# Gated-delta mixer tail: where the last head's output gate is stored, and when the residual halves are loaded during the early output projection

A Trainium2 kernel in Tile, reviewed for correctness before it was run.

## The reference

~~~python
import math
import jax, jax.numpy as jnp
from jax import lax
import numpy as np
D_MODEL = 1024
BATCH = 1
SEQ = 512
DEPTH = 2
N_MIXERS = 2
CHUNK = 64
A_HEADS = 8
A_DK = 128
A_DV = 128
A_CONV = 5
A_W = A_HEADS * A_DK
A_VW = A_HEADS * A_DV
A_CONV_CH = 2 * A_W + A_VW
A_IN = 2 * A_W + 2 * A_VW + 4 * A_HEADS
B_HEADS = 4
B_DK = 128
B_DV = 256
B_RANK = 16
B_TAU = 16.0
B_KW = B_HEADS * B_DK
B_VW = B_HEADS * B_DV
B_IN = 2 * B_KW + 2 * B_VW + 2 * B_RANK
D_FF = 4 * D_MODEL
DEEPNORM_ALPHA = (2 * DEPTH) ** 0.25
DEEPNORM_BETA = (8 * DEPTH) ** -0.25
LN_EPS = 1e-5
RMS_EPS = 1e-6
N_A_LAYERS = (DEPTH + 1) // 2
N_B_LAYERS = DEPTH // 2
kernel_name = "hybrid_gdn_gla_deepnorm_encoder"
F32 = jnp.float32
def _layernorm(x, g, b):
    xf = x.astype(F32)
    mu = jnp.mean(xf, axis=-1, keepdims=True)
    xc = xf - mu
    var = jnp.mean(xc * xc, axis=-1, keepdims=True)
    return (xc * lax.rsqrt(var + LN_EPS) * g.astype(F32) + b.astype(F32)).astype(x.dtype)
def _rmsnorm(x, g):
    return x * lax.rsqrt(jnp.mean(x * x, axis=-1, keepdims=True) + RMS_EPS) * g.astype(F32)
def _l2norm(x):
    return x * lax.rsqrt(jnp.sum(x * x, axis=-1, keepdims=True) + 1e-6)
def _flip(t):
    return jnp.flip(t, axis=2)
def _depthwise_conv(u, w):
    k = w.shape[0]
    return lax.conv_general_dilated(
        u, w[:, None, :], window_strides=(1,), padding=[(k // 2, k // 2)],
        dimension_numbers=("NWC", "WIO", "NWC"), feature_group_count=u.shape[-1])
def _gated_delta_chunked(q, k, v, beta, g):
    bn, h, s, dk = q.shape
    dv = v.shape[-1]
    n = s // CHUNK
    q = q.reshape(bn, h, n, CHUNK, dk)
    k = k.reshape(bn, h, n, CHUNK, dk)
    v = v.reshape(bn, h, n, CHUNK, dv)
    beta = beta.reshape(bn, h, n, CHUNK)
    gc = jnp.cumsum(g.reshape(bn, h, n, CHUNK), axis=-1)
    causal = jnp.tril(jnp.ones((CHUNK, CHUNK), bool))
    strict = jnp.tril(jnp.ones((CHUNK, CHUNK), bool), -1)
    decay_mat = jnp.exp(jnp.where(causal, gc[..., :, None] - gc[..., None, :], -jnp.inf))
    kb = k * beta[..., None]
    a_mat = jnp.where(strict, jnp.einsum('bhncd,bhnsd->bhncs', kb, k) * decay_mat, 0.0)
    lhs = a_mat + jnp.eye(CHUNK, dtype=F32)
    rhs = jnp.concatenate([v * beta[..., None], kb * jnp.exp(gc)[..., None]], axis=-1)
    sol = lax.linalg.triangular_solve(lhs, rhs, left_side=True, lower=True, unit_diagonal=True)
    u, w = sol[..., :dv], sol[..., dv:]
    qk = jnp.einsum('bhncd,bhnsd->bhncs', q, k) * decay_mat
    q_dec = q * jnp.exp(gc)[..., None]
    k_dec = k * jnp.exp(gc[..., -1:] - gc)[..., None]
    g_last = jnp.exp(gc[..., -1])
    xs = tuple(jnp.moveaxis(t, 2, 0) for t in (qk, q_dec, k_dec, u, w, g_last))
    def step(state, inp):
        qk_c, qd_c, kd_c, u_c, w_c, gl_c = inp
        v_new = u_c - jnp.einsum('bhcd,bhde->bhce', w_c, state)
        o = jnp.einsum('bhcd,bhde->bhce', qd_c, state) + jnp.einsum('bhcs,bhse->bhce', qk_c, v_new)
        state = state * gl_c[..., None, None] + jnp.einsum('bhcd,bhce->bhde', kd_c, v_new)
        return state, o
    s0 = jnp.zeros((bn, h, dk, dv), F32)
    _, o = lax.scan(step, s0, xs)
    return jnp.moveaxis(o, 0, 2).reshape(bn, h, s, dv)
def _gla_chunked(q, k, v, log_a):
    bn, h, s, dk = q.shape
    dv = v.shape[-1]
    n = s // CHUNK
    def to_chunks(t):
        return jnp.moveaxis(t.reshape(bn, h, n, CHUNK, t.shape[-1]), 2, 0)
    qc, kc, vc = to_chunks(q), to_chunks(k), to_chunks(v)
    bc = jnp.cumsum(to_chunks(log_a), axis=3)
    causal = jnp.tril(jnp.ones((CHUNK, CHUNK), bool))[:, :, None]
    def step(state, inp):
        q_c, k_c, v_c, b_c = inp
        dec = jnp.exp(jnp.where(causal, b_c[:, :, :, None, :] - b_c[:, :, None, :, :], -jnp.inf))
        scores = jnp.einsum('bhid,bhjd,bhijd->bhij', q_c, k_c, dec)
        o = jnp.einsum('bhid,bhde->bhie', q_c * jnp.exp(b_c), state) + jnp.einsum('bhij,bhje->bhie', scores, v_c)
        b_last = b_c[:, :, -1:, :]
        state = jnp.exp(b_last[:, :, 0, :])[..., None] * state + jnp.einsum(
            'bhjd,bhje->bhde', k_c * jnp.exp(b_last - b_c), v_c)
        return state, o
    s0 = jnp.zeros((bn, h, dk, dv), F32)
    _, o = lax.scan(step, s0, (qc, kc, vc, bc))
    return jnp.moveaxis(o, 0, 2).reshape(bn, h, s, dv)
def _mixer_gdn(h, w_in, conv_w, a_log, dt_bias, norm_g, w_out):
    bn, s, _ = h.shape
    proj = jnp.matmul(h, w_in).astype(F32)
    qkv = jax.nn.silu(_depthwise_conv(proj[..., :A_CONV_CH], conv_w.astype(F32)))
    z = proj[..., A_CONV_CH:A_CONV_CH + A_VW]
    ba = proj[..., A_CONV_CH + A_VW:].reshape(bn, s, 2, 2, A_HEADS)
    def heads(t, d):
        return t.reshape(bn, s, A_HEADS, d).transpose(0, 2, 1, 3)
    q = _l2norm(heads(qkv[..., :A_W], A_DK)) * (A_DK ** -0.5)
    k = _l2norm(heads(qkv[..., A_W:2 * A_W], A_DK))
    v = heads(qkv[..., 2 * A_W:], A_DV)
    beta = jax.nn.sigmoid(ba[:, :, 0]).transpose(2, 0, 3, 1)
    g = (-jnp.exp(a_log.astype(F32)) * jax.nn.softplus(ba[:, :, 1] + dt_bias.astype(F32))).transpose(2, 0, 3, 1)
    o_f = _gated_delta_chunked(q, k, v, beta[0], g[0])
    o_b = _flip(_gated_delta_chunked(_flip(q), _flip(k), _flip(v), _flip(beta[1]), _flip(g[1])))
    o = (o_f + o_b).transpose(0, 2, 1, 3)
    o = _rmsnorm(o, norm_g) * jax.nn.silu(z.reshape(bn, s, A_HEADS, A_DV))
    return jnp.matmul(o.reshape(bn, s, A_VW).astype(w_out.dtype), w_out)
def _mixer_gla(h, w_in, gate_w2, gate_b, norm_g, w_out):
    bn, s, _ = h.shape
    proj = jnp.matmul(h, w_in).astype(F32)
    def heads(t, d):
        return t.reshape(bn, s, B_HEADS, d).transpose(0, 2, 1, 3)
    q = heads(proj[..., :B_KW], B_DK) * (B_DK ** -0.5)
    k = heads(proj[..., B_KW:2 * B_KW], B_DK)
    v = heads(proj[..., 2 * B_KW:2 * B_KW + B_VW], B_DV)
    r = proj[..., 2 * B_KW + B_VW:2 * B_KW + 2 * B_VW]
    gl = proj[..., 2 * B_KW + 2 * B_VW:].reshape(bn, s, 2, B_RANK)
    gate_logit = jnp.einsum('bsnr,nrk->nbsk', gl, gate_w2.astype(F32)) + gate_b.astype(F32)[:, None, None, :]
    log_a = (jax.nn.log_sigmoid(gate_logit) / B_TAU).reshape(2, bn, s, B_HEADS, B_DK).transpose(0, 1, 3, 2, 4)
    o_f = _gla_chunked(q, k, v, log_a[0])
    o_b = _flip(_gla_chunked(_flip(q), _flip(k), _flip(v), _flip(log_a[1])))
    o = (o_f + o_b).transpose(0, 2, 1, 3)
    o = _rmsnorm(o, norm_g) * jax.nn.silu(r.reshape(bn, s, B_HEADS, B_DV))
    return jnp.matmul(o.reshape(bn, s, B_VW).astype(w_out.dtype), w_out)
def _sq_relu_mlp(h, w1, w2):
    a = jax.nn.relu(jnp.matmul(h, w1))
    return jnp.matmul(a * a, w2)
def setup_inputs(seed: int = 0) -> dict:
    key = jax.random.key(seed)
    ks = jax.random.split(key, 20)
    nrm = jax.random.normal
    x = nrm(ks[0], (BATCH, SEQ, D_MODEL), F32)
    a_w_in = nrm(ks[1], (N_A_LAYERS, D_MODEL, A_IN), F32) * D_MODEL ** -0.5
    a_conv = nrm(ks[2], (N_A_LAYERS, A_CONV, A_CONV_CH), F32) * A_CONV ** -0.5
    a_alog = jnp.log(jax.random.uniform(ks[3], (N_A_LAYERS, 2, A_HEADS), F32, 1.0, 16.0))
    dt = jnp.exp(jax.random.uniform(ks[4], (N_A_LAYERS, 2, A_HEADS), F32, math.log(1e-3), math.log(1e-1)))
    a_dt_bias = dt + jnp.log(-jnp.expm1(-dt))
    a_norm_g = 1.0 + 0.02 * nrm(ks[5], (N_A_LAYERS, A_DV), F32)
    a_w_out = nrm(ks[6], (N_A_LAYERS, A_VW, D_MODEL), F32) * (A_VW ** -0.5 * DEEPNORM_BETA)
    b_w_in = nrm(ks[7], (N_B_LAYERS, D_MODEL, B_IN), F32) * D_MODEL ** -0.5
    b_gate_w2 = nrm(ks[8], (N_B_LAYERS, 2, B_RANK, B_KW), F32) * B_RANK ** -0.5
    b_gate_b = 0.1 * nrm(ks[9], (N_B_LAYERS, 2, B_KW), F32)
    b_norm_g = 1.0 + 0.02 * nrm(ks[10], (N_B_LAYERS, B_DV), F32)
    b_w_out = nrm(ks[11], (N_B_LAYERS, B_VW, D_MODEL), F32) * (B_VW ** -0.5 * DEEPNORM_BETA)
    ln1_g = 1.0 + 0.02 * nrm(ks[12], (DEPTH, D_MODEL), F32)
    ln1_b = 0.02 * nrm(ks[13], (DEPTH, D_MODEL), F32)
    mlp_w1 = nrm(ks[14], (DEPTH, D_MODEL, D_FF), F32) * D_MODEL ** -0.5
    mlp_w2 = nrm(ks[15], (DEPTH, D_FF, D_MODEL), F32) * (D_FF ** -0.5 * DEEPNORM_BETA)
    ln2_g = 1.0 + 0.02 * nrm(ks[16], (DEPTH, D_MODEL), F32)
    ln2_b = 0.02 * nrm(ks[17], (DEPTH, D_MODEL), F32)
    return {"x": x, "a_w_in": a_w_in, "a_conv": a_conv, "a_alog": a_alog, "a_dt_bias": a_dt_bias,
            "a_norm_g": a_norm_g, "a_w_out": a_w_out, "b_w_in": b_w_in, "b_gate_w2": b_gate_w2,
            "b_gate_b": b_gate_b, "b_norm_g": b_norm_g, "b_w_out": b_w_out, "ln1_g": ln1_g,
            "ln1_b": ln1_b, "mlp_w1": mlp_w1, "mlp_w2": mlp_w2, "ln2_g": ln2_g, "ln2_b": ln2_b}
def reference(x, a_w_in, a_conv, a_alog, a_dt_bias, a_norm_g, a_w_out, b_w_in, b_gate_w2,
              b_gate_b, b_norm_g, b_w_out, ln1_g, ln1_b, mlp_w1, mlp_w2, ln2_g, ln2_b):
    for i in range(DEPTH):
        j = i // N_MIXERS
        if i % N_MIXERS == 0:
            m = _mixer_gdn(x, a_w_in[j], a_conv[j], a_alog[j], a_dt_bias[j], a_norm_g[j], a_w_out[j])
        else:
            m = _mixer_gla(x, b_w_in[j], b_gate_w2[j], b_gate_b[j], b_norm_g[j], b_w_out[j])
        x = _layernorm(DEEPNORM_ALPHA * x + m.astype(x.dtype), ln1_g[i], ln1_b[i])
        x = _layernorm(DEEPNORM_ALPHA * x + _sq_relu_mlp(x, mlp_w1[i], mlp_w2[i]).astype(x.dtype), ln2_g[i], ln2_b[i])
    return x
_drawn_inputs = setup_inputs
def setup_inputs(seed=0):
    import zlib
    import numpy as np
    out = dict(_drawn_inputs(seed))
    spreads = {}
    factors = {'a_norm_g': 8.0, 'b_gate_b': 6.308, 'b_norm_g': 8.0}
    for name, (base, spread) in spreads.items():
        noise = np.random.default_rng([zlib.crc32(name.encode()), seed]).standard_normal(out[name].shape)
        drawn = base * np.exp(spread * noise) if base else spread * noise
        out[name] = __import__('jax').numpy.asarray(drawn.astype(out[name].dtype))
    for name, factor in factors.items():
        out[name] = (out[name] * factor).astype(out[name].dtype)
    return out
~~~

## The kernel before

This version deadlocked:

~~~text
DeadlockException: Deadlock detected!
Tile z_4798 (needed by I-4799, InstDMACopy from kernel.py::37) is waiting for a slot of tag 'sil' of pool 'gdn' (bufs=3); all of that tag's slots are held by sil_3379, sil_4008, sil_4414.
Tile wst_5636 (needed by I-5637, InstDMACopy from kernel.py::37) is waiting for a slot of tag 'wst' (without tag= or offset=, a tile's tag is its name) of pool 'wst' (bufs=3); all of that tag's slots are held by wst_5099, wst_5105, wst_5111.
Tile wh_5101 (needed by I-5103, InstTensorCopy from kernel.py::72) is waiting for a slot of tag 'wh' (without tag= or offset=, a tile's tag is its name) of pool 'whl' (bufs=3); all of that tag's slots are held by wh_4805, wh_4811, wh_4817.
Tile lnp_5622 (needed by I-5623, InstDMACopy from kernel.py::137) is waiting for a slot of tag 'ath' of pool 'gdn' (bufs=1); all of that tag's slots are held by ath_4903.
Tile lnp_5624 (needed by I-5625, InstDMACopy from kernel.py::137) is waiting for a slot of tag 'atl' of pool 'gdn' (bufs=1); all of that tag's slots are held by atl_4904.
Tile oa_5030 (needed by I-5031, InstMatmult from kernel.py::85) is waiting for a slot of tag 'pj' of pool 'pspj' (bufs=3); all of that tag's slots are held by oa_4821, oa_4891, oa_4971.
If the tiles on a line above must be live at the same time, raise bufs= for their tag or give some of them another tag.
  line 1254, in kernel: with tile.TileContext(nc) as tc:
~~~

Parts that the change does not touch are left out, as marked.

~~~python
import contextlib
import math
import numpy as np
import concourse.bass as bass
from concourse import mybir
from concourse.masks import make_identity
F32 = mybir.dt.float32
F32R = mybir.dt.float32r
BF16 = mybir.dt.bfloat16
F16 = mybir.dt.float16
AF = mybir.ActivationFunctionType
ALU = mybir.AluOpType
AX = mybir.AxisListType
PSUM = bass.MemoryType.PSUM
P = 128
S = 512
D = 1024
KT = D // P
NT = S // P
FF = 4096
ALPHA = 4.0 ** 0.25
LN_EPS = 1e-5
RMS_EPS = 1e-6
class Ctx:
    def __init__(self, tc, nc, pools):
        self.tc, self.nc = tc, nc
        self.const, self.big, self.wst, self.whl, self.small = pools
        nc_ = nc
        self.ident = self.const.tile([P, P], F32, name="ident")
# ... lines 30 to 41 left out
    def in_order(self, engine):
# ... lines 43 to 47 left out
        for i in list(traced[start:]):
            if i.engine == engine:
                if prev is not None:
                    self.tc.add_manual_dep(
# ... lines 52 to 55 left out
    def banks(self, **bufs):
        with contextlib.ExitStack() as es:
            self.psum = {tag: es.enter_context(self.tc.tile_pool(name="ps" + tag, bufs=n, space=PSUM))
                         for tag, n in bufs.items()}
            yield
    def bank(self, shape, dt, name, tag):
        return self.psum[tag].tile(list(shape), dt, name=name, tag=tag)
    def split(self, src, shape, pool=None):
        nc = self.nc
        if pool is None:
            hi = self.whl.tile(shape, F32R, name="wh", tag="wh")
            lo = self.whl.tile(shape, F32R, name="wl", tag="wl")
        else:
            pool, hi, lo, bufs = pool
            hi = pool.tile(shape, F32R, name=hi, tag=hi, bufs=bufs)
            lo = pool.tile(shape, F32R, name=lo, tag=lo, bufs=bufs)
# ... lines 72 to 74 left out
    def wcols(self, w, c0, n=P, pool=None):
        st = self.wst.tile([P, KT, n], F32, name="wst", tag="wst")
        self.dma(st, w[:, c0:c0 + n].rearrange("(k p) n -> p k n", p=P))
        return self.split(st, [P, KT, n], pool)
    def wrows(self, w, r0, c0, pool=None):
        st = self.wst.tile([P, 2, 512], F32, name="wst", tag="wst")
# ... lines 81 to 94 left out
    def proj_halves(self, specs):
        out = [self.bank([P, S], F32, name=name, tag=tag) for _, name, tag in specs]
        for hf in range(2):
            sl = slice(hf * 256, hf * 256 + 256)
            for ps, ((wh, wl), _, _) in zip(out, specs):
                n = wh.shape[-1]
# ... lines 101 to 104 left out
    def new_x(self):
        self.xth = self.big.tile([P, KT, S], F32R, name="xth", tag="xth")
        self.xtl = self.big.tile([P, KT, S], F32R, name="xtl", tag="xtl")
# ... lines 108 to 119 left out
    def rsqrt(self, out, x, n, scale, eps):
        nc = self.nc
        v = self.small.tile([P, n], F32, name="rsv", tag="rsv")
        y = self.small.tile([P, n], F32, name="rsy", tag="rsy")
        t = self.small.tile([P, n], F32, name="rst", tag="rst")
# ... lines 125 to 139 left out
    def layernorm(self, z, out, par, last=False):
        nc = self.nc
        st = self.small.tile([P, 2, 6], F32, name="bst", tag="bst")
        mv = self.small.tile([P, 2], F32, name="bmv", tag="bmv")
        rstd = self.small.tile([P, 1], F32, name="rstd", tag="rstd")
# ... lines 145 to 156 left out
    def new_xt(self):
        self.xt = [self.big.tile([P, D], F32, name=f"xt{t}", tag=f"xt{t}") for t in range(NT)]
    def xh(self, t):
        return [self.xt[t][:, 0:512], self.xt[t][:, 512:1024]]
    def out_part(self, w, ks, lhs, z, tag, hf):
        nc = self.nc
        ws = [self.wrows(w, k * P, hf * 512) for k in ks[::2]]
        for t in range(NT):
            ps = self.bank([P, 512], F32, name="oa", tag=tag)
            sl = slice(t * P, (t + 1) * P)
            for i, k in enumerate(ks):
                ah, al = lhs(k, sl)
                wh, wl = ws[i // 2]
                self.mm3(ps, ah, al, wh[:, i % 2, :], wl[:, i % 2, :], i == 0, i == len(ks) - 1)
            nc.vector.scalar_tensor_tensor(z[t][hf], z[t][hf], ALPHA, ps, ALU.mult, ALU.add)
    def out_pieces(self, w, ks, lhs, z, tag, halves=(0, 1), piece=2):
        for hf in halves:
            ws = [self.wrows(w, k * P, hf * 512) for k in ks[::2]]
            for t in range(NT):
                ps = self.bank([P, 512], F32, name="oa", tag=tag)
                sl = slice(t * P, (t + 1) * P)
                for i, k in enumerate(ks):
# ... lines 179 to 181 left out
                    if i == len(ks) - 1:
                        self.nc.vector.scalar_tensor_tensor(z[t][hf], z[t][hf], ALPHA, ps, ALU.mult, ALU.add)
                    if i % piece == piece - 1:
                        yield 0.68 * piece, 0.0
    def out_last(self, w, ks, lhs, z, tags, par, homes=None, xtags=("tp",)):
        nc = self.nc
        homes = iter(homes or [None] * len(ks))
        ws = [[self.wrows(w, k * P, hf * 512, next(homes)) for k in ks[::2]] for hf in range(2)]
        for t in range(NT):
            sl = slice(t * P, (t + 1) * P)
            pss = []
            for hf in range(2):
                ps = self.bank([P, 512], F32, name="ob", tag=tags[(2 * t + hf) % len(tags)])
                nc.tensor.matmul(ps, self.ident, z[t][hf], start=True, stop=False)
                for i, k in enumerate(ks):
                    ah, al = lhs(k, sl)
                    wh, wl = ws[hf][i // 2]
                    self.mm3(ps, ah, al, wh[:, i % 2, :], wl[:, i % 2, :], False, i == len(ks) - 1)
                pss.append(ps)
            self.layernorm(pss, self.xh(t), par)
            self.xpose(t, self.xt[t], xtags)
def mlp(c, w1, w2, g, b, out=None, extra=None):
    tc, nc = c.tc, c.nc
    V, A, T = nc.vector, nc.scalar, nc.tensor
    G = 4
    GF = FF // G // P
    HF = GF // 2
    HT = S // 2
    with c.banks(pj=2, X=2, Y=2, Z=2), tc.tile_pool(name="mlp", bufs=2) as pool:
        par = c.load_ln(g, b, lambda i: pool.tile([P, 512], F32, name=f"ln{i}", bufs=1))
# ... lines 212 to 214 left out
        RING = {"ah": ("ah", "al", 2), "w2": ("w2h", "w2l", 3), "raw": ("w2r", "w2r", 10)}
# ... lines 216 to 220 left out
        def raw():
            return pool.tile([P, 2, 512], F32, name="w2r", tag="w2r", bufs=10)
# ... lines 223 to 239 left out
        def new_h():
            return [pool.tile([P, HF, S], F32, name="h", tag="h", bufs=3) for _ in range(2)]
        def feature(gi, f, h):
            act(c.proj_cm(w1, (gi * GF + f) * P, "pj"), h[f // HF][:, f % HF, :])
        def pair(src, where="ah"):
            return c.split(src, [P, HF, HT], pool=ring(where))
        def add(t, hf, ps, op=ALU.add):
            xs = c.xh(t)[hf]
            if (t, hf) not in touched:
                touched.add((t, hf))
                V.scalar_tensor_tensor(xs, xs, ALPHA, ps, ALU.mult, op)
            else:
# ... lines 252 to 254 left out
        def second(gi, h, a, nxt):
# ... lines 256 to 272 left out
            X, Y = banks("X"), banks("Y")
# ... lines 274 to 278 left out
            Z = banks("Z")
            product(Z, pair(a12), 2, True)
            s1 = pool.tile([P, HF, HT], F32, name="s1", tag="s1", bufs=1)
# ... lines 282 to 312 left out
            W = banks("Z")
# ... lines 314 to 318 left out
        def last(gi, h):
# ... lines 320 to 327 left out
            for t in range(NT):
                sl = slice(t % 2 * P, t % 2 * P + P)
                for hf in range(2):
                    ps = c.bank([P, 512], F32, name="pl", tag="XYZ"[(2 * t + hf) % 3])
                    for k in range(GF):
                        wh, wl = ws[4 * hf + k // 2]
                        ah, al = a[t // 2, k // HF]
                        c.mm3(ps, ah[:, k % HF, sl], al[:, k % HF, sl], wh[:, k % 2, :], wl[:, k % 2, :], k == 0, k == GF - 1)
                    add(t, hf, ps)
                c.layernorm(c.xh(t), c.xh(t), par, last=out is not None)
                if out is None:
# ... lines 339 to 354 left out
        if extra:
            extra(lambda: pool.tile([P, P], F32, name="tmp", tag="tmp", bufs=2))
# ... lines 357 to 377 left out
def sel_masks(c, pool, tmp):
# ... lines 379 to 381 left out
    for w in (1, 2, 4, 8, 16, 32, 64, 128):
# ... lines 383 to 390 left out
        if w != 2:
            m = pool.tile([P, P], mybir.dt.uint8, name=f"mu{w}", tag=f"mu{w}", bufs=1)
# ... lines 393 to 399 left out
B_H, B_DV = 4, 256
class GlaConst:
    def __init__(self, c, pool, gate_b, norm_g, tmp):
        nc = c.nc
        self.masks = sel_masks(c, pool, tmp)
        self.gb = pool.tile([P, 2, B_H], F32, name="gb", bufs=1)
        nc.gpsimd.dma_start(self.gb, gate_b.rearrange("n (h p) -> p n h", p=P), allow_slow_non_contiguous=True)
        self.ngb = pool.tile([P, 2, B_H], F32, name="ngb", bufs=1)
        nc.gpsimd.tensor_scalar(self.ngb, self.gb, -1.0, None, ALU.mult)
        self.gcol = pool.tile([P, B_DV // P], F32, name="gcol", bufs=1)
        nc.gpsimd.dma_start(self.gcol, norm_g.rearrange("(i p) -> p i", p=P), allow_slow_non_contiguous=True)
def gla(c, gc, w_in, gate_w2, w_out, ln_g, ln_b):
    tc, nc = c.tc, c.nc
    H = B_H
    with c.banks(ac=2, tp=2, pj=4), tc.tile_pool(name="gla", bufs=2) as pool:
        oth = pool.tile([P, KT, S], F32R, name="oth", tag="oth", bufs=1)
        otl = pool.tile([P, KT, S], F32R, name="otl", tag="otl", bufs=1)
        gst = c.wst.tile([P, KT, 48], F32, name="gst", tag="wst")
# ... lines 418 to 425 left out
        glh = pool.tile([48, S], F32R, name="glh", tag="glh", bufs=1)
        gll = pool.tile([48, S], F32R, name="gll", tag="gll", bufs=1)
        nc.scalar.copy(glh, gps[:48, :])
        nc.vector.tensor_tensor(gll, gps[:48, :], glh.bitcast(F32), ALU.subtract)
        w2f = c.wst.tile([48, S], F32, name="w2f", tag="wst")
# ... lines 431 to 433 left out
        w2h = pool.tile([48, S], F32R, name="w2h", tag="w2h", bufs=1)
        w2l = pool.tile([48, S], F32R, name="w2l", tag="w2l", bufs=1)
        nc.scalar.copy(w2h, w2f)
        nc.vector.tensor_tensor(w2l, w2f, w2h.bitcast(F32), ALU.subtract)
        par = c.load_ln(ln_g, ln_b, lambda i: pool.tile([P, 512], F32, name=f"ln{i}", bufs=1))
        g = (glh, gll, w2h, w2l, gc.gb, gc.ngb, gc.gcol)
        heads = [GlaHead(c, pool, h, w_in, g, gc.masks, oth, otl) for h in range(H)]
        z = [c.xh(t) for t in range(NT)]
        lhs = lambda k, sl: (oth[:, k, sl], otl[:, k, sl])
        early = list(range(KT // 2))
        with c.in_order(mybir.EngineType.PE):
            list(heads[0].qk(qk0))
            heads[0].gates(0)
            heads[0].gates(1)
            def stream():
                for h in range(H):
                    yield from heads[h].vr()
                    yield from heads[h + 1].qk() if h + 1 < H else c.out_pieces(w_out, early, lhs, z, "pj")
            work = stream()
            def behind(n):
# ... lines 454 to 456 left out
            after = None
            level = heads[0].levels()
            next(level)
            for h in range(H):
                for s in level:
# ... lines 462 to 464 left out
                    if s in (16, 32) and h + 1 < H:
                        heads[h + 1].gates(s // 32)
                level = heads[h + 1].levels() if h + 1 < H else iter(())
                heads[h].states(behind, level)
                after = heads[h].norm
            behind(2)
            after()
# ... lines 472 to 475 left out
class GlaHead:
# ... lines 477 to 479 left out
    def t2(self, name, bufs=2):
        return self.pool.tile([P, S], F32, name=name, tag=name, bufs=bufs)
    def gates(self, d):
        c, h = self.c, self.h
        V, A = c.nc.vector, c.nc.scalar
        glh, gll, w2h, w2l, gb, ngb, _ = self.consts
        if d == 0:
            self.F = self.pool.tile([P, 2, S], F32, name="F", tag="F", bufs=2)
# ... lines 488 to 498 left out
    def qk(self, ps=None):
        c, h = self.c, self.h
        A = c.nc.scalar
# ... lines 502 to 519 left out
    def vr(self):
        c, h, pool = self.c, self.h, self.pool
        A = c.nc.scalar
        v0 = 2 * B_H * P + h * B_DV
        r0 = v0 + B_H * B_DV
        self.v = pool.tile([P, NT, B_DV], F32, name="v", tag="v", bufs=2)
        self.sr = pool.tile([P, NT, B_DV], F32, name="sr", tag="sr", bufs=2)
        ps = None
        for q in range(KT // 2):
            st = c.wst.tile([P, 2, 2 * B_DV], F32, name="wst", tag="wst")
# ... lines 530 to 546 left out
    def levels(self):
        c, pool, q, k = self.c, self.pool, self.q, self.k
        V, A, T = c.nc.vector, c.nc.scalar, c.nc.tensor
        t2 = self.t2
        F = self.F
        self.E = E = pool.tile([P, 2, S], F32, name="E", tag="E", bufs=1)
        c.nc.gpsimd.memset(E, 1.0)
        self.sc = sc = pool.tile([P, NT, P], F32, name="sc", tag="sc", bufs=2)
# ... lines 555 to 595 left out
    def states(self, behind, level):
        c, pool, q, k, v, sc = self.c, self.pool, self.q, self.k, self.v, self.sc
        V, A, T = c.nc.vector, c.nc.scalar, c.nc.tensor
        t2 = self.t2
        F, E = self.F, self.E
# ... lines 601 to 610 left out
        for d in range(2):
# ... lines 612 to 615 left out
            o = pool.tile([P, NT, P], F32, name=f"kdt{d}", tag=f"kdt{d}", bufs=1)
# ... lines 617 to 620 left out
        for i in range(NT - 1):
            for d in range(2):
# ... lines 623 to 627 left out
                nw = pool.tile([P, B_DV], F32, name=f"st{d}", tag=f"st{d}", bufs=3)
# ... lines 629 to 634 left out
        self.ss = c.small.tile([P, NT], F32, name="ss", tag="ss")
        self.ob = {}
        for n in (1, 2, 0, 3):
# ... lines 638 to 645 left out
            o = pool.tile([P, B_DV], F32, name="o", tag="o", bufs=4)
            A.copy(o, ops)
            sq = pool.tile([P, B_DV], F32, name="sq", tag="sq", bufs=1)
            A.activation(sq, o, AF.Square, accum_out=self.ss[:, n:n + 1])
            self.ob[n] = o
    def norm(self):
        c, h = self.c, self.h
        V, A, T = c.nc.vector, c.nc.scalar, c.nc.tensor
        gcol = self.consts[-1]
        rs = c.small.tile([P, NT], F32, name="rs", tag="rs")
# ... lines 656 to 666 left out
A_H = 8
# ... lines 668 to 707 left out
class GdnConst:
    def __init__(self, c, pool, w_in, a_log, dt_bias, conv_w, norm_g, behind):
        self.c, self.pool = c, pool
        nc = c.nc
        G, V = nc.gpsimd, nc.vector
        self.cum = [pool.tile([P, P], F32, name=f"cum{d}", tag="vn", bufs=9) for d in range(2)]
        for d in range(2):
            self.tri(self.cum[d], d, False, 1.0, 0.0)
        self.ones = pool.tile([P, P], F32, name="ones", tag="vn", bufs=9)
        V.memset(self.ones, 1.0)
        self.pz = {}
        for s in (4, 8, 16, 32, 64):
            self.pz[s] = pool.tile([P, 2 * NT, P], F16, name=f"pz{s}", bufs=1)
            V.memset(self.pz[s], 0.0)
        self.gates(w_in, a_log, dt_bias, behind)
        cw = pool.tile([120, P], F32, name="cw0", tag="cf", bufs=2)
# ... lines 724 to 726 left out
        self.cw = pool.tile([P, 5, 24], F32, name="cw", bufs=1)
        V.tensor_copy(self.cw, ps[:, :120].rearrange("p (k t) -> p k t", k=5))
        self.ng = pool.tile([P, 1], F32, name="ng", bufs=1)
        nc.scalar.dma_start(self.ng, norm_g.unsqueeze(1), allow_slow_non_contiguous=True)
        self.masks()
    def tri(self, t, d, strict, keep, drop):
        G = self.c.nc.gpsimd
# ... lines 734 to 736 left out
    def masks(self):
        c, pool = self.c, self.pool
        G = c.nc.gpsimd
        self.idb = pool.tile([P, P], BF16, name="idb", bufs=1)
        G.tensor_copy(self.idb, c.ident)
        self.idh = pool.tile([P, P], F16, name="idh", bufs=1)
        G.tensor_copy(self.idh, c.ident)
        sf = pool.tile([P, 2, P], F32, name="self", tag="E", bufs=2)
        G.memset(sf, 0.0)
        for s in range(3):
            G.affine_select(out=sf, in_=sf, compare_op=ALU.not_equal, fill=1.0, base=-2 * s,
                            pattern=[[-1, 2], [0, P]], channel_multiplier=1)
        self.sel = pool.tile([P, 2, P], BF16, name="sel", bufs=1)
        G.tensor_copy(self.sel, sf)
        self.rs = pool.tile([P, NT, P], BF16, name="rsp", bufs=1)
        G.memset(self.rs, 0.0)
        self.nd = pool.tile([P, P], F32, name="nd", bufs=1)
        G.tensor_scalar(self.nd, c.ident, -1.0, 1.0, ALU.mult, ALU.add)
        self.same4 = pool.tile([P, P], F16, name="same4", bufs=1)
        self.off = {}
        prev = None
        for w in (4, 8, 16, 32):
            f = pool.tile([P, P], F32, name="blk", tag="cf", bufs=2)
            G.memset(f, 1.0)
            fv = f.rearrange("p (a b) -> p a b", b=w)
            G.affine_select(out=fv, in_=fv, compare_op=ALU.is_ge, fill=0.0, base=0,
                            pattern=[[-w, P // w], [0, w]], channel_multiplier=1)
            G.affine_select(out=fv, in_=fv, compare_op=ALU.is_ge, fill=0.0, base=w - 1,
                            pattern=[[w, P // w], [0, w]], channel_multiplier=-1)
            if w == 4:
                G.tensor_copy(self.same4, f)
            else:
                m = pool.tile([P, NT, P], F16, name=f"off{w // 2}", bufs=1)
                G.tensor_tensor(m, f.unsqueeze(1).to_broadcast([P, NT, P]), prev.unsqueeze(1).to_broadcast([P, NT, P]),
                                ALU.subtract)
                self.off[w // 2] = m
            prev = f
        ic = pool.tile([P, P // 4, 4], F32, name="ic", tag="cf", bufs=2)
        G.tensor_copy(ic, c.ident.rearrange("p (b c) -> p b c", c=4))
        n = P // 4
        while n > 1:
            n //= 2
            G.tensor_tensor(ic[:, :n, :], ic[:, :n, :], ic[:, n:2 * n, :], ALU.add)
        self.ic = pool.tile([P, 4], F16, name="icc", bufs=1)
        G.tensor_copy(self.ic, ic[:, 0, :])
    def gates(self, w_in, a_log, dt_bias, behind):
        c, pool = self.c, self.pool
        nc = c.nc
        G, V = nc.gpsimd, nc.vector
        M = 4 * A_H
        H2 = 2 * A_H
        bia = pool.tile([P, H2], F32, name="bia", bufs=1)
        coef = pool.tile([P, M], F32, name="coef", bufs=1)
        nc.scalar.dma_start(bia, dt_bias.rearrange("d h -> (d h)").partition_broadcast(P))
        nc.scalar.dma_start(coef[:, H2:], a_log.rearrange("d h -> (d h)").partition_broadcast(P))
        st = c.wst.tile([P, KT, M], F32, name="bst", tag="wst")
        b0 = 4 * A_H * P
        c.dma(st, w_in[:, b0:b0 + M].rearrange("(k p) n -> p k n", p=P))
        with c.tc.issue_after(behind.ins):
            wh, wl = c.split(st, [P, KT, M])
            k0 = c.wcols(w_in, A_H * P)
            nc.scalar.activation(coef[:, H2:], coef[:, H2:], AF.Exp)
        V.memset(coef[:, :H2], 1.0)
        ps, self.k0 = c.proj_halves([((wh, wl), "bap", "ch"), (k0, "pjk", "ac")])
        yr = pool.tile([M, S], F32, name="yr", tag="E", bufs=2)
        nc.scalar.copy(yr, ps[:M, :])
        tps = c.bank([P, NT, P], F32, name="gtp", tag="tp")
        for n in range(NT):
            nc.tensor.transpose(tps[:, n, :M], yr[:, n * P:(n + 1) * P], c.ident[:M, :M])
        def row(name, tag=None, bufs=1):
            return pool.tile([P, NT, M], F32, name=name, tag=tag or name, bufs=bufs)
        def bc(t, n):
            return t.unsqueeze(1).to_broadcast([P, NT, n])
        y = row("gy")
        V.tensor_scalar(y[:, :, 0:H2], tps[:, :, 0:H2], -1.0, None, ALU.mult)
        V.tensor_tensor(y[:, :, H2:M], tps[:, :, H2:M], bc(bia, H2), ALU.add)
        e = row("ge", "on", 2)
        nc.scalar.activation(e, y, AF.Abs)
        nc.scalar.activation(e, e, AF.Exp, scale=-1.0)
        dn = row("gd", "on", 2)
        V.tensor_scalar(dn, e, 2.0, None, ALU.add)
        V.reciprocal(dn, dn)
        V.tensor_tensor(e, e, dn, ALU.mult)
        V.tensor_tensor(dn, e, e, ALU.mult)
        pl = row("gl", "E", 2)
        V.tensor_scalar(pl, dn, -2.0 / 17, None, ALU.mult)
        for n in (15, 13, 11, 9, 7, 5, 3):
            V.scalar_tensor_tensor(pl, pl, -2.0 / n, dn, ALU.add, ALU.mult)
        V.scalar_tensor_tensor(pl, pl, -2.0, e, ALU.add, ALU.mult)
        V.tensor_scalar(y, y, 0.0, -1.0, ALU.max, ALU.mult)
        V.tensor_tensor(y, y, pl, ALU.add)
        self.last = V.tensor_tensor(y, y, bc(coef, M), ALU.mult)
        self.lnb = y[:, :, 0:H2].rearrange("p n (d h) -> p n d h", d=2)
        self.beta = pool.tile([P, NT, 2, 8], F32, name="beta", bufs=1)
        nc.scalar.activation(self.beta, self.lnb, AF.Exp)
        gps = c.bank([P, 4, NT, 8], F32, name="gcp", tag="ac")
        for d in range(2):
            src = y[:, :, 16 + 8 * d:24 + 8 * d]
            nc.tensor.matmul(gps[:, d, :, :], self.cum[d], src, start=True, stop=True)
            nc.tensor.matmul(gps[:, 2 + d, :, :], self.ones, src, start=True, stop=True)
        self.gc = pool.tile([P, NT, 2, 8], F32, name="gc", bufs=1)
        self.tot = pool.tile([P, NT, 2, 8], F32, name="tot", bufs=1)
        for d in range(2):
            V.tensor_copy(self.gc[:, :, d, :], gps[:, d, :, :])
            V.tensor_copy(self.tot[:, :, d, :], gps[:, 2 + d, :, :])
        self.egl = pool.tile([P, NT, 2, 8], F32, name="egl", bufs=1)
        nc.scalar.activation(self.egl, self.tot, AF.Exp)
def gdn(c, w_in, conv_w, a_log, dt_bias, norm_g, w_out, ln_g, ln_b, x):
    tc, nc = c.tc, c.nc
    with c.banks(ch=2, pj=3, tp=1, ac=2), tc.tile_pool(name="gdn", bufs=1) as pool:
        last = load_x(c, x, ("ac", "ch", "tp"))
        g = GdnConst(c, pool, w_in, a_log, dt_bias, conv_w, norm_g, last)
        hi = [c.big.tile([P, 2, S], F32R, name=f"oh{t}", tag=f"xt{t}") for t in range(NT)]
        lo = [pool.tile([P, S], F32R, name="ol", tag="ol", bufs=A_H) for h in range(A_H)]
        heads = [GdnHead(c, pool, g, h, w_in, hi[h // 2][:, h % 2, :], lo[h]) for h in range(A_H)]
        lhs = lambda k, sl: (hi[k // 2][:, k % 2, sl], lo[k][:, sl])
        z = [[None, None] for t in range(NT)]
        early = list(range(6))
        def load_z(hf):
            tl = pool.tile([P, NT, S], F32, name="z", tag="sil", bufs=3)
            for t in range(NT):
                z[t][hf] = tl[:, t, :]
                c.dma(z[t][hf], x[t * P:(t + 1) * P, 512 * hf:512 * hf + 512])
        done = set()
        def project():
            todo = [(h, ci) for h in range(A_H) for ci in heads[h].weights()] + [(A_H, 4 * A_H - 1)]
            ws = {0: None}
            for i, (h, ci) in enumerate(todo):
                kind, of = divmod(ci, A_H)
                if i + 1 < len(todo):
                    ws[i + 1] = c.wcols(w_in, todo[i + 1][1] * P)
                if h < A_H and (i == 0 or todo[i - 1][0] != h):
                    if h >= 3:
                        yield "op", h - 3
                    if h >= 4:
                        yield "finish", h - 4
                    heads[h].slots()
                if h == A_H:
                    yield "finish", A_H - 4
                    heads[-1].sz = pool.tile([P, 4, S], F32, name="sil", tag="sil", bufs=3)[:, 0, :]
                if i == 0:
                    ps = g.k0
                else:
                    wh, wl = ws.pop(i)
                    ps = c.bank([P, S], F32, "pj" + "qkvz"[kind], "pj")
                    for k in range(KT):
                        c.mm3(ps, wh[:, k, :], wl[:, k, :], c.xth[:, k, :], c.xtl[:, k, :], k == 0, k == KT - 1)
                        if k < KT - 1:
                            yield 0.69, 0.0
                A = nc.scalar
                if kind < 3:
                    head = heads[of]
                    head.conv(head.sil[:, (1, 0, 2)[kind], :], ps, ci)
                    if h == 0 and kind == 0:
                        c.exp_ln_after(A.activation(head.kq, head.kq, AF.Silu))
                        done.add(("kq", 0))
                    elif kind == 2:
                        t = head.sil if h else head.v
                        if h:
                            heads[h - 1].sz = head.sil[:, 3, :]
                        c.exp_ln_after(A.activation(t, t, AF.Silu))
                        done.add(("kq", h))
                        if h:
                            done.add(("vz", h - 1))
                elif h < A_H:
                    A.copy(heads[h].sil[:, 3, :], ps)
                else:
                    c.exp_ln_after(A.activation(heads[-1].sz, ps, AF.Silu))
                    done.add(("vz", A_H - 1))
                yield 0.69, 0.0
            yield "finish", early[-1]
            for hf in range(2):
                load_z(hf)
                yield from c.out_pieces(w_out, early, lhs, z, "pj", (hf,), 1)
        def each(what):
            for head in heads:
                yield from getattr(head, what)(done)
        with c.in_order(mybir.EngineType.PE):
            Weave(done).run({w: each(w) for w in ("solve", "recur", "rows", "finish")}, project())
        par = c.load_ln(ln_g, ln_b, lambda j: pool.tile([P, S], F32, name="lnp", tag=("ath", "atl", "a4", "Xd")[j]))
        c.new_x()
        c.new_xt()
        c.out_last(w_out, [6, 7], lhs, z, ("ac", "pj"), par)
class GdnHead:
    def __init__(self, c, pool, g, h, w_in, ohi, olo):
        self.c, self.pool, self.g, self.h, self.w_in, self.ohi, self.olo = c, pool, g, h, w_in, ohi, olo
    def t2(self, name, bufs, dt=F32):
        return self.pool.tile([P, NT, P], dt, name=name, tag=name, bufs=bufs)
    def t8(self, name, bufs):
        return self.pool.tile([P, 2 * NT, P], F16, name=name, tag=name, bufs=bufs)
    def bank(self, name, dt=F32, shape=(P, NT, P), tag="ac"):
        return self.c.bank(shape, dt, name, tag)
    def kc(self, n):
        return self.kq[:, 0, n * P:(n + 1) * P]
    def qc(self, n):
        return self.kq[:, 1, n * P:(n + 1) * P]
    def conv(self, a, ps, ci):
        V, A, g = self.c.nc.vector, self.c.nc.scalar, self.g
        A.mul(a, ps, g.cw[:, 2, ci:ci + 1])
        for k in (0, 1, 3, 4):
            d = k - 2
            lo, hi = max(0, -d), S - max(0, d)
            V.scalar_tensor_tensor(a[:, lo:hi], ps[:, lo + d:hi + d], g.cw[:, k, ci:ci + 1], a[:, lo:hi],
                                   ALU.mult, ALU.add)
    def weights(self):
        h = self.h
        out = [] if h == 0 else [3 * A_H + h - 1]
        return out + [A_H + h, h, 2 * A_H + h]
    def slots(self):
        self.sil = self.pool.tile([P, 4, S], F32, name="sil", tag="sil", bufs=3)
        self.kq = self.sil[:, 0:2, :]
        self.v = self.sil[:, 2, :]
    def rows(self, done):
        c, pool, g, h = self.c, self.pool, self.g, self.h
        V, A, T = c.nc.vector, c.nc.scalar, c.nc.tensor
        yield "kq", h
        yield 0.0, 4.0 if h == 0 else 5.5
        kq = self.kq
        ssp = c.small.tile([P, 2, NT], F32, name="ssp", tag="ssp")
        junk = pool.tile([P, P], F32, name="junk", tag="junk", bufs=2)
        for i in range(2):
            ps = self.bank("ktp", tag="tp")
            for n in range(NT):
                T.transpose(ps[:, n, :], kq[:, i, n * P:(n + 1) * P], c.ident)
            if i == 0:
                self.kt = self.t2("kt", 3)
                A.copy(self.kt, ps)
            for n in range(NT):
                A.activation(junk, ps[:, n, :], AF.Square, accum_out=ssp[:, i, n:n + 1])
            yield 0.45, 4.0 if i == 0 else 6.0
        lnr = c.small.tile([P, 2, NT], F32, name="lnr", tag="lnr")
        V.tensor_scalar(lnr, ssp, 1e-6, None, ALU.add)
        A.activation(lnr, lnr, AF.Ln)
        V.tensor_scalar(lnr[:, 0, :], lnr[:, 0, :], -0.5, None, ALU.mult)
        V.tensor_scalar(lnr[:, 1, :], lnr[:, 1, :], -0.5, -0.5 * math.log(P), ALU.mult, ALU.add)
        rw = c.small.tile([P, NT, 2], F32, name="rw", tag="rw")
        c0 = c.small.tile([P, NT, 2], F32, name="c0", tag="c0")
        self.cj = cj = c.small.tile([P, NT, 2], F32, name="cj", tag="cj")
        gc, lnb = g.gc[:, :, :, h], g.lnb[:, :, :, h]
        rk = lnr[:, 0, :].unsqueeze(2).to_broadcast([P, NT, 2])
        V.tensor_tensor(rw, gc, rk, ALU.add)
        rs = g.rs
        r1 = c.small.tile([P, NT, 2], F32, name="r1", tag="r1")
        V.tensor_copy(rs[:, :, 0:2], rw)
        V.tensor_tensor(r1, rw, rs[:, :, 0:2], ALU.subtract)
        V.tensor_copy(rs[:, :, 2:4], r1)
        V.tensor_tensor(r1, r1, rs[:, :, 2:4], ALU.subtract)
        V.tensor_copy(rs[:, :, 4:6], r1)
        rtp = self.bank("rtp", BF16, tag="tp")
        for n in range(NT):
            T.transpose(rtp[:, n, :], rs[:, n, :], g.idb)
        self.rt = pool.tile([P, S], BF16, name="rt", tag="rt", bufs=2)
        A.copy(self.rt, rtp.rearrange("p n i -> p (n i)"))
        V.tensor_tensor(c0, rk, gc, ALU.subtract)
        V.tensor_tensor(cj, c0, lnb, ALU.add)
        self.fq = c.small.tile([P, NT], F32, name="fq", tag="fq")
        V.tensor_tensor(self.fq, lnr[:, 1, :], lnr[:, 0, :], ALU.subtract)
        A.activation(self.fq, self.fq, AF.Exp)
        neg = c.small.tile([P, NT, 2], F32, name="neg", tag="neg")
        A.activation(neg, rw, AF.Exp)
        V.tensor_scalar(neg, neg, -1.0, None, ALU.mult)
        kds = c.small.tile([P, NT, 2], F32, name="kds", tag="kds")
        V.tensor_tensor(kds, c0, g.tot[:, :, :, h], ALU.add)
        A.activation(kds, kds, AF.Exp)
        V.tensor_tensor(kds, kds, g.beta[:, :, :, h], ALU.mult)
        self.neg, self.kds = neg, kds
        yield 0.25, 2.0
        done.add(("rows", h))
    def solve(self, done):
        c, pool, g, h = self.c, self.pool, self.g, self.h
        V, A, T, G = c.nc.vector, c.nc.scalar, c.nc.tensor, c.nc.gpsimd
        U = 2 * NT
        t8 = self.t8
        yield "rows", h
        kk = self.bank("kk", tag="tp")
        for n in range(NT):
            T.matmul(kk[:, n, :], self.kc(n), self.kc(n), start=True, stop=True)
        yield 0.9, 0.0
        ath, atl = t8("ath", 1), t8("atl", 1)
        kks = self.t2("on", 2)
        V.tensor_tensor(kks, kk, g.nd.unsqueeze(1).to_broadcast([P, NT, P]), ALU.mult)
        ex, eps = [], []
        for d in range(2):
            ps = self.bank("ep")
            T.matmul(ps, g.sel[:, d, :], self.rt, start=True, stop=True)
            e = self.t2("E", 2)
            for n in range(NT):
                A.activation(e[:, n, :], ps[:, n, :], AF.Exp, bias=self.cj[:, n, d:d + 1])
            G.affine_select(out=e, in_=e, compare_op=ALU.is_ge, fill=0.0, base=0,
                            pattern=[[0, NT], [1 - 2 * d, P]], channel_multiplier=2 * d - 1)
            ex.append(e)
            eps.append(ps)
        self.qd = []
        for d, e in enumerate(ex):
            at = kks if d else self.t2("on", 2)
            V.tensor_tensor(at, e, kks, ALU.mult)
            us = slice(d * NT, (d + 1) * NT)
            A.copy(ath[:, us, :], at)
            G.tensor_tensor(atl[:, us, :], at, ath[:, us, :], ALU.subtract)
        for d, ps in enumerate(eps):
            x = self.t2("qd", 4)
            A.activation(x, ps, AF.Exp)
            V.tensor_tensor(x, self.kq[:, 1, :].rearrange("p (n i) -> p n i", n=NT), x, ALU.mult)
            self.qd.append(x)
        a4 = t8("a4", 1)
        V.tensor_tensor(a4, ath, g.same4.unsqueeze(1).to_broadcast([P, U, P]), ALU.mult)
        yield 0.45, 8.5
        icb = g.ic.unsqueeze(1).to_broadcast([P, U, 4])
        dc = None
        for it in range(3):
# ... lines 1047 to 1049 left out
            nd = pool.tile([P, U, 4], F16, name="dc", tag="dc", bufs=2)
# ... lines 1051 to 1134 left out
        self.xf = pool.tile([P, U, P], F32, name="xf", tag="xf", bufs=1)
# ... lines 1136 to 1150 left out
    def recur(self, done):
        c, pool, g, h = self.c, self.pool, self.g, self.h
        V, A, T = c.nc.vector, c.nc.scalar, c.nc.tensor
# ... lines 1154 to 1156 left out
        for step in range(NT):
            ns = (step, NT - 1 - step)
            rhs = [None, None]
            for d, n in enumerate(ns):
                if cur[d] is None:
                    rhs[d] = self.vt[:, n, :]
                else:
                    m1 = self.bank("m1", shape=(P, P), tag="ch")
                    T.matmul(m1, self.kc(n), cur[d], start=True, stop=True)
                    rhs[d] = pool.tile([P, P], F32, name="r", tag="r", bufs=3)
# ... lines 1167 to 1170 left out
            for d, n in enumerate(ns):
# ... lines 1172 to 1174 left out
                if step < NT - 1:
                    vds[d] = pool.tile([P, P], F32, name="vd", tag="vd", bufs=3)
                    A.mul(vds[d], m2, self.kds[:, n, d:d + 1])
                vn = pool.tile([P, P], F32, name="vn", tag="vn", bufs=9)
# ... lines 1179 to 1181 left out
            if step < NT - 1:
                for d, n in enumerate(ns):
                    m3 = self.bank("m3", shape=(P, P), tag="ch")
                    T.matmul(m3, self.kt[:, n, :], vds[d], start=True, stop=True)
                    sn = pool.tile([P, P], F32, name="sn", tag="sn", bufs=10)
# ... lines 1187 to 1200 left out
    def finish(self, done):
        yield "op", self.h
        c, pool, g, op = self.c, self.pool, self.g, self.op
        V, A, T = c.nc.vector, c.nc.scalar, c.nc.tensor
        ss = c.small.tile([P, NT], F32, name="oss", tag="ss")
        junk = pool.tile([P, P], F32, name="junk", tag="junk", bufs=2)
        for n in range(NT):
            A.activation(junk, op[:, n, :], AF.Square, accum_out=ss[:, n:n + 1])
        rs_ = c.small.tile([P, NT], F32, name="ors", tag="rs")
# ... lines 1210 to 1220 left out
        p = pool.tile([P, S], F32, name="p", tag="on", bufs=2)
        V.scalar_tensor_tensor(p, otp.rearrange("p n i -> p (n i)"), g.ng[:, 0:1], self.sz, ALU.mult, ALU.mult)
        A.copy(self.ohi, p)
        V.tensor_tensor(self.olo, p, self.ohi.bitcast(F32), ALU.subtract)
        yield 0.45, 2.5
        done.add(("finish", self.h))
_INS = ["x", "a_w_in", "a_conv", "a_alog", "a_dt_bias", "a_norm_g", "a_w_out", "b_w_in", "b_gate_w2",
        "b_gate_b", "b_norm_g", "b_w_out", "ln1_g", "ln1_b", "mlp_w1", "mlp_w2", "ln2_g", "ln2_b"]
def body(tc, nc, a, out):
    with contextlib.ExitStack() as es:
        def pool(name, bufs, **kw):
            return es.enter_context(tc.tile_pool(name=name, bufs=bufs, **kw))
        c = Ctx(tc, nc, (pool("const", 1), pool("big", 1), pool("wst", 3), pool("whl", 3), pool("small", 4)))
        x = a["x"][0]
        gdn(c, a["a_w_in"][0], a["a_conv"][0], a["a_alog"][0], a["a_dt_bias"][0], a["a_norm_g"][0],
            a["a_w_out"][0], a["ln1_g"][0], a["ln1_b"][0], x)
        with tc.tile_pool(name="gcst", bufs=1) as gp:
# ... lines 1238 to 1242 left out
def kernel(**inputs):
# ... lines 1244 to 1248 left out
    for name in _INS:
        v = np.ascontiguousarray(inputs[name])
        arrays[f"in_{name}"] = v
        aps[name] = nc.dram_tensor(f"in_{name}", v.shape, mybir.dt.from_np(v.dtype), kind="ExternalInput").ap()
    out = nc.dram_tensor("out_0", (1, S, D), F32, kind="ExternalOutput").ap()
# ... lines 1254 to 1258 left out
~~~

## The change

The change clears the slot deadlock at the end of the gated-delta layer. The last head's SiLU gate moves out of the three-slot `sil` ring into a weight-staging slot, so the two residual halves follow head 7 directly in that ring. Each residual load then waits in the weave until the recurrence of the head whose slot it inherits has been traced. The early output projection can then run behind heads 6 and 7 without the ordered PE stream waiting on work that comes later in it.

~~~diff
--- before.py
+++ after.py
@@ -871,10 +871,9 @@
                     if h >= 4:
                         yield "finish", h - 4
                     heads[h].slots()
                 if h == A_H:
-                    yield "finish", A_H - 4
-                    heads[-1].sz = pool.tile([P, 4, S], F32, name="sil", tag="sil", bufs=3)[:, 0, :]
+                    heads[-1].sz = c.wst.tile([P, S], F32, name="sz", tag="wst")
                 if i == 0:
                     ps = g.k0
                 else:
                     wh, wl = ws.pop(i)
@@ -905,8 +904,9 @@
                     done.add(("vz", A_H - 1))
                 yield 0.69, 0.0
             yield "finish", early[-1]
             for hf in range(2):
+                yield "op", early[-1] + hf
                 load_z(hf)
                 yield from c.out_pieces(w_out, early, lhs, z, "pj", (hf,), 1)
         def each(what):
             for head in heads:
~~~

## The check

The check is the build for the chip, then a run in the instruction-level simulator with its race detector on. The run must end, and the outputs must be finite and agree with the reference within bounds. The ways it can end:

A. it passes
B. a data race: two accesses to the same memory (SBUF, PSUM or DRAM) that nothing orders, a PSUM bank conflict among them
C. a semaphore race: a wait that different increments can meet, or an increment or clear that is not ordered with a wait and can change what the wait sees
D. deadlock or hang: instructions wait on each other for ever, whether the build finds the cycle, the simulator stops, or the run times out
E. NaN or inf turns up in an output or on the way
F. wrong values: finite, but they differ from the reference by more than the check allows
G. a read of memory that was never written or still holds another tile's data, or an access out of bounds
H. the build refuses the kernel: no space, an operand or instruction that the hardware rules do not allow, or a check of the builder such as low-precision accumulation
I. the chip stops the program with an error

## The review, before the run

**Ring `sil` (3 slots), the ring that deadlocked.** First writers in code order are now heads 0–7 (indices 0–7), then z for `hf=0` (index 8) and z for `hf=1` (index 9). Index i needs `sil` i−3 to be free. Head h's tile holds its own k, q and v, plus the z gate of head h−1 through `heads[h - 1].sz = head.sil[:, 3, :]`. It is therefore free after op(h) and finish(h−1).

- The existing gates for heads, `"op", h - 3` and `"finish", h - 4`, follow this rule exactly.
- Index 8 needs op(5) and finish(4). `yield "finish", early[-1]` waits for finish(5), and `finish` itself begins with `yield "op", self.h`. The new `"op", 5` is redundant.
- Index 9 needs op(6) and finish(5). The new `yield "op", early[-1] + hf` gives op(6), and finish(5) is already past.
- At the end the ring holds z0, z1 and head 7, which is three tiles for three slots.

Before, the last gate was index 8, so z0 was index 9 and needed op(6). Three `oa` banks filled, and the fourth blocked the ordered PE stream ahead of head 6's matmuls. Now every accessor that must release a slot is traced before the load that needs it.

**Ring `wst` (3 slots), the place that deserves the least trust.** `sz` holds one slot from its SiLU until finish(7), which is traced after both `out_pieces` halves.

- Two slots remain for three `wrows` per half. Each staging tile dies at its own `split`, so two slots can rotate.
- The `split` needs `wh`/`wl` (3 slots). Half 0 takes those of the last three projection weights, whose matmuls are earlier on PE. Half 1 takes half 0's, whose matmuls are also earlier.
- `out_last` with `[6, 7]` needs one `wrows` per half, so two.
- The first write of `sz` waits only for its own projection and for an older staging tile to be split. Ordered first writes delay the next `wrows` DMA but close no cycle.

**Size and shape.** `sz` is `[P, S]` F32, 2 KiB per partition. The `wst` slot is already 4 KiB from `[P, KT, P]`. `finish` reads `self.sz` as a 2-D operand beside `otp` in PSUM and `p` in SBUF, so it has one PSUM input. The pool gains no space.

**Weave.** The project generator already yields `("op", n)`, so the form is known to the scheduler. Waiting for op(6) needs nothing further from project: `("vz", 6)` is set at head 7's v and `("vz", 7)` before `out_pieces`. Removing `yield "finish", A_H - 4` loses no protection, because `sz` no longer takes a `sil` slot.

**PSUM.** `pj`, `ch`, `tp` and `ac` use 3+2+1+2 = 8 banks, unchanged. `oa` is released by the vector add into z, and z can now arrive. The `kk` tile in the one-bank `tp` tag spans a yield, but that yield carries zero latency and the code is untouched. The changed interleaving at the tail leaves a small chance that another one-slot tag meets its next user in a bad order.

**Races and semaphores.** ACT writes `sz` and VectorE reads it in a tracked tile. The z tiles are DMA-written, updated by VectorE, then read by PE through `nc.tensor.matmul(ps, self.ident, z[t][hf], ...)`. Tile derives these orders and no manual semaphore is involved.

**Uninitialised reads.** `A.activation(heads[-1].sz, ps, AF.Silu)` fills all 512 columns. `load_z` fills all four row tiles of each half before their first add.

**Numerics.** z becomes ALPHA·x plus heads 0–5. `out_last` adds z through the identity and then heads 6 and 7, so each head counts once and ALPHA is applied once. The gate value is the same SiLU as before; only its storage moved.

**Not closed by visible code.** The Weave class and parts of `solve` and `recur` are left out, and the earlier build never got as far as running, so a second hidden slot cycle or a value fault cannot be fully excluded.

Chances: A 0.74, B 0.02, C 0.01, D 0.13, E 0.01, F 0.04, G 0.02, H 0.02, I 0.01.

Forecast: A

## The result

The version produced NaN or inf.

~~~text
NonfiniteError: dt.float32@ep_4305_set:[[512, 128], [1, 128]]_acted has 446 nonfinite elements, 2.72216796875%
~~~

## The repair

A later version passed the same check. Against the failing version:

~~~diff
--- before.py
+++ after.py
@@ -659,18 +659,19 @@
         for i in range(2):
             ps = c.bank([P, NT, P], F32, name="otp", tag="tp")
             for n in range(NT):
                 T.transpose(ps[:, n, :], self.ob[n][:, i * P:(i + 1) * P], c.ident)
             hi = self.oth[:, 2 * h + i, :].rearrange("p (n t) -> p n t", n=NT)
             lo = self.otl[:, 2 * h + i, :].rearrange("p (n t) -> p n t", n=NT)
             A.mul(hi, ps, gcol[:, i:i + 1])
             V.scalar_tensor_tensor(lo, ps, gcol[:, i:i + 1], hi.bitcast(F32), ALU.mult, ALU.subtract)
 A_H = 8
+NEG = -1e30
 class Weave:
     def __init__(self, done):
         self.done, self.t = done, 0.0
         self.ready, self.wants = {}, {}
     def step(self, name, gen):
         want = self.wants.get(name)
         if want is not None and want not in self.done:
             return "blocked"
         self.wants[name] = None
@@ -742,18 +743,23 @@
         self.idh = pool.tile([P, P], F16, name="idh", bufs=1)
         G.tensor_copy(self.idh, c.ident)
         sf = pool.tile([P, 2, P], F32, name="self", tag="E", bufs=2)
         G.memset(sf, 0.0)
         for s in range(3):
             G.affine_select(out=sf, in_=sf, compare_op=ALU.not_equal, fill=1.0, base=-2 * s,
                             pattern=[[-1, 2], [0, P]], channel_multiplier=1)
         self.sel = pool.tile([P, 2, P], BF16, name="sel", bufs=1)
         G.tensor_copy(self.sel, sf)
+        self.mi = [pool.tile([P, P], BF16, name=f"mi{d}", bufs=1) for d in range(2)]
+        for d in range(2):
+            t = pool.tile([P, P], F32, name="tri", tag="cf", bufs=2)
+            self.tri(t, d, False, 0.0, NEG)
+            G.tensor_copy(self.mi[d], t)
         self.rs = pool.tile([P, NT, P], BF16, name="rsp", bufs=1)
         G.memset(self.rs, 0.0)
         self.nd = pool.tile([P, P], F32, name="nd", bufs=1)
         G.tensor_scalar(self.nd, c.ident, -1.0, 1.0, ALU.mult, ALU.add)
         self.same4 = pool.tile([P, P], F16, name="same4", bufs=1)
         self.off = {}
         prev = None
         for w in (4, 8, 16, 32):
             f = pool.tile([P, P], F32, name="blk", tag="cf", bufs=2)
@@ -1006,47 +1012,46 @@
         c, pool, g, h = self.c, self.pool, self.g, self.h
         V, A, T, G = c.nc.vector, c.nc.scalar, c.nc.tensor, c.nc.gpsimd
         U = 2 * NT
         t8 = self.t8
         yield "rows", h
         kk = self.bank("kk", tag="tp")
         for n in range(NT):
             T.matmul(kk[:, n, :], self.kc(n), self.kc(n), start=True, stop=True)
         yield 0.9, 0.0
+        eps, self.qd = [], []
+        for d in range(2):
+            ps = self.bank("ep")
+            T.matmul(ps, g.sel[:, d, :], self.rt, start=True, stop=True)
+            x = self.t2("qd", 4)
+            A.activation(x, ps, AF.Exp)
+            V.tensor_tensor(x, self.kq[:, 1, :].rearrange("p (n i) -> p n i", n=NT), x, ALU.mult)
+            self.qd.append(x)
+            eps.append(ps)
+        yield 0.45, 2.2
         ath, atl = t8("ath", 1), t8("atl", 1)
         kks = self.t2("on", 2)
         V.tensor_tensor(kks, kk, g.nd.unsqueeze(1).to_broadcast([P, NT, P]), ALU.mult)
-        ex, eps = [], []
-        for d in range(2):
-            ps = self.bank("ep")
-            T.matmul(ps, g.sel[:, d, :], self.rt, start=True, stop=True)
+        ex = []
+        for d, ps in enumerate(eps):
+            T.matmul(ps, g.idb, g.mi[d].unsqueeze(1).to_broadcast([P, NT, P]), start=False, stop=True, skip_group_check=True)
             e = self.t2("E", 2)
             for n in range(NT):
                 A.activation(e[:, n, :], ps[:, n, :], AF.Exp, bias=self.cj[:, n, d:d + 1])
-            G.affine_select(out=e, in_=e, compare_op=ALU.is_ge, fill=0.0, base=0,
-                            pattern=[[0, NT], [1 - 2 * d, P]], channel_multiplier=2 * d - 1)
-            ex.append(e)
-            eps.append(ps)
-        self.qd = []
-        for d, e in enumerate(ex):
             at = kks if d else self.t2("on", 2)
             V.tensor_tensor(at, e, kks, ALU.mult)
             us = slice(d * NT, (d + 1) * NT)
             A.copy(ath[:, us, :], at)
             G.tensor_tensor(atl[:, us, :], at, ath[:, us, :], ALU.subtract)
-        for d, ps in enumerate(eps):
-            x = self.t2("qd", 4)
-            A.activation(x, ps, AF.Exp)
-            V.tensor_tensor(x, self.kq[:, 1, :].rearrange("p (n i) -> p n i", n=NT), x, ALU.mult)
-            self.qd.append(x)
+            ex.append(e)
         a4 = t8("a4", 1)
         V.tensor_tensor(a4, ath, g.same4.unsqueeze(1).to_broadcast([P, U, P]), ALU.mult)
-        yield 0.45, 8.5
+        yield 0.45, 7.5
         icb = g.ic.unsqueeze(1).to_broadcast([P, U, 4])
         dc = None
         for it in range(3):
             ps = self.bank("hp", shape=(P, U, 4))
             for u in range(U):
                 T.matmul(ps[:, u, :], a4[:, u, :], g.ic if dc is None else dc[:, u, :], start=True, stop=True)
             nd = pool.tile([P, U, 4], F16, name="dc", tag="dc", bufs=2)
             V.tensor_tensor(nd, icb, ps, ALU.subtract)
             dc = nd
~~~

## Which parts matter

Each of these was run through the same check:

- only the part of the repair at lines 1025 to 1030 (from `G.affine_select(out=e, in_=e, compare_op=ALU.is_ge, fill=0.0, base=0,`) of the failing version: was refused by the build ("IndexError: list index out of range /   line 692, in run: got = self.step(name, chains[name]) /   line 679, in step: got = next(gen, None)")
- only the part of the repair at lines 1036 to 1043 (from `for d, ps in enumerate(eps):`) of the failing version: was refused by the build ("IndexError: slice (Some(8), Some(12), None) for dimension 1 is out of range [0, 8] for [128, 8, 128] /   line 692, in run: got = self.step(name, chains[name]) /   line 679, in step: got = next(gen, None)")
- the repair without its part at lines 1018 to 1021 (from `ex, eps = [], []`) of the failing version: produced NaN or inf ("NonfiniteError: ath_672 has 18610 nonfinite elements, 14.19830322265625%")
- the repair without its part at lines 1025 to 1030 (from `G.affine_select(out=e, in_=e, compare_op=ALU.is_ge, fill=0.0, base=0,`) of the failing version: was refused by the build ("IndexError: list index out of range /   line 693, in run: got = self.step(name, chains[name]) /   line 680, in step: got = next(gen, None)")
- the repair without its part at lines 1036 to 1043 (from `for d, ps in enumerate(eps):`) of the failing version: was refused by the build ("IndexError: list index out of range /   line 693, in run: got = self.step(name, chains[name]) /   line 680, in step: got = next(gen, None)")
- only the part of the repair at lines 668 to 668 (from `class Weave:`) of the failing version: produced NaN or inf, as before

## Why

**The fault is in lines the change does not touch.** In `solve`, the decay matrix is exponentiated first and masked afterwards:

- `A.activation(e[:, n, :], ps[:, n, :], AF.Exp, bias=self.cj[:, n, d:d + 1])`
- `G.affine_select(out=e, in_=e, compare_op=ALU.is_ge, fill=0.0, base=0,`

The matmul with `g.sel[:, d, :]` adds the three bf16 parts of `rw` and spreads the sum over all partitions. `ps` therefore holds gc_i + rk_i at column i. The bias is `cj`, which is rk_j − gc_j + ln β_j at partition j. The exponent at (j, i) is gc_i − gc_j + rk_i + rk_j + ln β_j.

The select keeps i ≥ j for d = 0 and j ≥ i for d = 1. There the decay difference is at most zero. On the dropped side the sign flips and the difference grows with distance.

**Size of the exponent.** The reference draws exp(a_log) from 1 to 16, and the drawn biases run from about −6.9 to about −2.25. Softplus of a bias near the top, −2.25, plus a projection of spread about 1 averages roughly 0.16. With such a bias a coefficient of 8 gives about 1.3 per position; a smaller bias gives much less. The kernel's chunk is 128 positions (the reference's is 64), so the decay difference in the far corner of such a head reaches about 160; the rk and ln β terms change it by only a few units. Float32 exp overflows above about 88.7.

**The message fits.** The view `[[512, 128], [1, 128]]` has 128 columns, so it is the per-chunk Exp and not the 512-column Exp that fills `qd`. 446 of 16384 is the printed 2.72216796875%. A corner triangle of side 29 holds 435 elements and one of side 30 holds 465, so the count is what overflow only at the largest distances would leave. The finiteness check objects at the ACT result, before the select.

The version before deadlocked at build, so these lines did not run in it. This version built and ran, so its slot repair worked at least to this point.

**What cures it.** The repair masks the exponent, as the reference does with `jnp.exp(jnp.where(causal, ..., -jnp.inf))`. These lines act together:

- `NEG = -1e30` and the `g.mi` tiles hold 0 on the kept side and −1e30 on the dropped side.
- `T.matmul(ps, g.idb, ..., start=False, stop=True, skip_group_check=True)` adds that mask onto `ps`, so Exp gives 0 there. The `affine_select` is no longer needed.
- The `qd` loop moves ahead of the mask matmul, because `qd` needs exp of the unmasked `ps`. The Trainium skill's PSUM page allows a synchronised read of a partial sum in the middle of a group.

No overflow is produced any more, so this removes the cause and does not merely hide the report. The yield costs 2.2 and 7.5 appear to steer the interleaving; most of `Weave` is left out.

**Part runs.**

- `NEG` alone produced NaN or inf as before.
- The repair without its part at lines 1018 to 1021 resets `eps` and makes fresh `ep` banks with neither mask nor select. It failed with `ath_672 has 18610 nonfinite elements`. That shows values too large for `ath`, which is F16, on the unmasked side; F16 overflows above 65504, about exp(11), well before float32 does.
- The other four were refused with an `IndexError`: a list stays empty or grows while it is iterated. They say nothing about the overflow.

A smaller repair would be to clamp the exponent before Exp (not run).

**Not settled:** which head, chunk and direction `ep_4305` belongs to, where exactly the 446 elements lie, and whether the final outputs would have been right had the run continued.

## On a chip

Probably no harm. By the code, every reader of `e` other than the `affine_select` itself comes after it, and it writes 0.0 over the side that overflows. Nothing shown tells what the chip's Exp returns for such large inputs or how GpSimd's select treats an inf, and no chip run is shown.

## The review in hindsight

The review gave E 0.01 and forecast a pass. Its step "**Numerics.** z becomes ALPHA·x plus heads 0–5" and "The gate value is the same SiLU as before" are right for the changed tail, but the step looks at no values outside it. It did write that "the earlier build never got as far as running", but it turned that into a general reserve instead of reading `solve` for values.

The two lines at fault were printed, not left out. Set beside the reference, `A.activation(e[:, n, :], ps[:, n, :], AF.Exp, ...)` followed by `G.affine_select(out=e, in_=e, ...)` shows the order reversed: the reference puts the `where` inside the `exp`. With `setup_inputs` giving exp(a_log) up to 16 and a chunk of 128, a minute of arithmetic puts the dropped corner above 88 for a head with a coefficient of 8 and a bias near the top of its range.

The slot counting for `sil` and `wst` was the right work for the change itself, and the run bears it out: the build found no slot deadlock. The "second hidden slot cycle" it feared did not appear.

## What to carry to other kernels

When a version's predecessor failed at build, that build gives no evidence about its arithmetic; review all visible value paths, not only the lines in the diff. For a masked exponential, check that the mask is applied to the exponent and not to the result, and bound the exponent on the dropped side with the real input ranges and chunk length. A finiteness check on intermediates rejects an overflow in an ACT result even where the next instruction would overwrite it.
